# A change to a kernel

A Trainium2 kernel in raw Bass. Each change is traced through the code before it is run; then its result is given, and at the end why.

## The inputs

From the reference program:

~~~python
D_MODEL = 1024
BATCH = 1
SEQ = 256
DEPTH = 2
BLOCK = 128
HEAD_DIM = 64
N_HEADS_FOX = 16
N_HEADS_DIL = 16
WIDTH_FOX = N_HEADS_FOX * HEAD_DIM
WIDTH_DIL = N_HEADS_DIL * HEAD_DIM
DIL_PATTERNS = ((128, 1), (512, 4), (2048, 16))
N_HEADS_RET = 4
RET_QK_DIM = 256
RET_V_DIM = 512
RET_CHUNK = 128
ROT_BASE = 10000.0
EPS = 1e-6
NEG = -1e30
N_EVEN = (DEPTH + 1) // 2
N_ODD = DEPTH // 2
EVEN_IN = 4 * WIDTH_FOX + N_HEADS_FOX + 4 * WIDTH_DIL
EVEN_MIX = WIDTH_FOX + WIDTH_DIL
ODD_IN = 2 * N_HEADS_RET * RET_QK_DIM + 2 * N_HEADS_RET * RET_V_DIM
ODD_MIX = N_HEADS_RET * RET_V_DIM
f32 = jnp.float32
N_HEADS = 8
N_KV = 2
HPG = N_HEADS // N_KV
ATTN_W = N_HEADS * HEAD_DIM
KV_W = N_KV * HEAD_DIM
CONV_CH = D_MODEL - ATTN_W
CONV_W = 3
D_MIX = ATTN_W + CONV_CH
CMP_BLOCK = 32
CMP_STRIDE = 16
CMP_HIDDEN = 256
SEL_BLOCK = 64
SEL_TOPN = 16
WINDOW = 512
WIN_QBLOCK = 128
SEL_QCHUNK = 64
D_FF = 2816
N_EXPERTS = 8
TOP_K = 2
D_FF_EXPERT = 1408
N_DENSE = (DEPTH + 1) // 2
def setup_inputs(seed=0):
    out = dict(first_inputs(seed))
    for name, value in second_inputs(seed + 1).items():
        if name != "x":
            out[name + "_2"] = value
    return out
def setup_inputs(seed=0):
    import zlib
    import numpy as np
    out = dict(_drawn_inputs(seed))
    spreads = {}
    factors = {'even_norm': 4.29, 'cmp_pos_2': 4.638, 'cmp_b1_2': 8.0, 'cmp_b2_2': 8.0, 'odd_norm': 8.0}
    for name, (base, spread) in spreads.items():
        noise = np.random.default_rng([zlib.crc32(name.encode()), seed]).standard_normal(out[name].shape)
        drawn = base * np.exp(spread * noise) if base else spread * noise
        out[name] = jnp.asarray(drawn.astype(out[name].dtype))
    for name, factor in factors.items():
        out[name] = (out[name] * factor).astype(out[name].dtype)
    return out
~~~

## The kernel

This version passes the check below. Parts that the changes do not touch are left out, as marked.

~~~python
from contextlib import ExitStack
import numpy as np
import concourse.bass as bass
from concourse import mybir
P = 128
S = 256
NT = S // P
D = 1024
KD = D // P
SLOT = 2048
RING, RING_BEFORE = 3, 4
HD = 64
# ... lines 13 to 20 left out
NE = 8
# ... lines 22 to 60 left out
C_CAUSAL = C_NORM + KD
C_CMP = C_CAUSAL + 384
C_ROW = C_CMP + 2 * NCMP
C_RANK = C_ROW + 2
# ... lines 65 to 71 stand in the diff
O_COS = O_RET + RH * 384
O_SIN = O_COS + S
N_EXTRA = O_SIN + S
# ... lines 75 to 86 left out
def shape_constants():
    c = np.zeros((P, N_CONST), np.float32)
# ... lines 89 to 112 left out
    ang = inv[:, None] * np.arange(S, dtype=np.float32)[None, :]
    odd[:, O_COS:O_COS + S] = np.cos(ang.astype(np.float64))
# ... lines 115 to 120 stand in the diff
    return c, np.stack([even, odd])
class Ticks:
    def __init__(self, eng, sem):
        self.eng, self.sem, self.n = eng, sem, 0
# ... lines 125 to 127 left out
    def sync(self):
        self.eng.wait_ge(self.sem, self.n)
def build(nc, a, out):
    ctx = ExitStack()
    with ctx:
        def sb(name, shape, dt=F32):
            return ctx.enter_context(nc.sbuf_tensor(name, shape, dt))
        def sem(name):
            return ctx.enter_context(nc.semaphore(name))
        raw = [sb(f"raw{j}", [P, SLOT]) for j in range(RING_BEFORE)]
        raw_end = nc.sbuf_base
        w_hi = [sb(f"w_hi{j}", [P, SLOT], F32R) for j in range(RING)]
        w_lo = [sb(f"w_lo{j}", [P, SLOT], F32R) for j in range(RING)]
        for group, j in ((w_hi, 2), (w_lo, 3)):
            group.append(nc.alloc_sbuf_tensor_at(f"w_in_raw{j}", [P, SLOT], F32R, offset=raw_end - 4 * SLOT * (RING_BEFORE - j)))
        x_hi, x_lo = sb("x_hi", [P, KD, S], F32R), sb("x_lo", [P, KD, S], F32R)
# ... lines 144 to 147 left out
        const = sb("const", [P, N_CONST])
# ... lines 149 to 164 left out
        extra = sb("extra", [P, N_EXTRA])
        def view(at, shape):
            n = int(np.prod(shape))
            names = " ".join("abc"[:len(shape)])
            return arena[:, at:at + n].rearrange(f"p ({names}) -> p {names}", **dict(zip("abc", shape)))
# ... lines 170 to 202 left out
        hid = extra[:, 0:120].rearrange("p (a b c) -> p a b c", a=2, b=2)
        kc2 = extra[:, 120:150]
        hid_rows = y_spare[1][0:60, 12:14, :].rearrange("p a b -> p (a b)")
        soT = y_spare[1][:, 8:12, :]
        hid_v = extra[:, 512:1024].rearrange("p (m g h c) -> p m g h c", m=2, g=2, h=4)
        rows24 = prob[0:48, 0, 0:S]
        gates = extra[:, 288:336].rearrange("p (a b) -> p a b", a=NT)
        g_ps = [ctx.enter_context(nc.psum_tensor(f"g_ps{j}", [P, 512], F32)) for j in range(3)]
        a_ps = [ctx.enter_context(nc.psum_tensor(f"a_ps{j}", [P, 512], F32)) for j in range(4)]
        o_ps = ctx.enter_context(nc.psum_tensor("o_ps", [P, 512], F32))
        zero_col = sb("zero_col", [P, 1])
        f_acc = view(0, (NT, D))
        end_sum = tiny[:, 252:256].rearrange("p (t n) -> p t n", t=NT)
        end_eps, end_mean, end_bias, end_var = tiny[:, 251:252], tiny[:, 232:234], tiny[:, 234:236], tiny[:, 236:238]
        upto = view(6144, (NT, S))
        def rounded(name, at, shape):
            return nc.alloc_sbuf_tensor_at(name, [P, *shape], F32R, offset=at)
        sel = rounded("sel", arena_at + 4 * 6656, (NT, 2, P))
        back = rounded("back", arena_at + 4 * 7680, (2, S))
        o_hi = rounded("o_hi", arena_at + 4 * 2048, (2, D))
        o_lo = rounded("o_lo", prob_at + 4 * 1536, (2, D))
        t_hi, t_lo = (u.rearrange("p a b -> p (a b)")[:, FT * P:FT * P + NT * D].rearrange("p (a b) -> p a b", a=NT)
# ... lines 225 to 235 stand in the diff
        squares_to = y_spare[0][:, 8:16, :].rearrange("p a b -> p (a b)").rearrange("p (t d) -> p t d", t=NT)
# ... lines 237 to 239 left out
        oyT = view(0, (16, S))
# ... lines 241 to 246 left out
        ident = const[:, C_ID:C_ID + P]
# ... lines 248 to 269 left out
        r_sc, r_dec, r_out, r_norm, r_tr, r_hi, r_lo = (
            sem("r_" + n) for n in ("sc", "dec", "out", "norm", "tr", "hi", "lo"))
# ... lines 272 to 278 left out
        m_now, m_sel, m_x, m_xhi, m_xlo = (sem("m_" + n) for n in ("now", "sel", "x", "xhi", "xlo"))
        m_thi, m_tlo, m_ohi = (sem("m_" + n) for n in ("thi", "tlo", "ohi"))
        m_silu, m_hid = sem("m_silu"), sem("m_hid")
        m_tr, m_back, m_ytr, m_yhi, m_y, m_osb, m_sct, m_acc = (
# ... lines 283 to 289 stand in the diff
                                   + [(L_IN[l] + c, n) for l in range(DEPTH) for c, n in [(0, 5)] + sorted((c, 1) for c in (I_W1[-1], *I_U, *I_C, *I_B))])
# ... lines 291 to 297 left out
        oT2 = view(4096, (KD, S))
        def gate_even(u):
            return arena[:, 512 * u:512 * u + 512]
        def pairs_even(b):
# ... lines 302 to 305 left out
            return [dict(q=[q_[b0:b0 + 64, p, :] for b0 in (0, 64)], k=[k_[b0:b0 + 64, p, :] for b0 in (0, 64)],
                         v=[[v_[t][:, HD * h:HD * h + HD] for t in range(NT)] for h in (2 * p, 2 * p + 1)],
                         mask="dil" if b else "causal", fox=None if b else 2 * p, gate=None, group=p,
                         first=True, last=True, k_ready=copied(at_k + p // 2),
# ... lines 310 to 313 left out
        def pairs_sparse(l):
            jobs = []
            for p in range(NH // 2):
                g = p // 2
                ready = L_IN[l] + (I_KS, I_Q[1])[g]
                for br in range(2):
                    k, vv = [skd[b:b + 64, br, g, :] for b in (0, 64)], [sv[:, t, br, g * HD:(g + 1) * HD] for t in range(NT)]
                    jobs.append(dict(q=[sq[b:b + 64, p, :] for b in (0, 64)], k=k, v=[vv, vv], mask="causal", fox=None,
                                     gate=8 * (1 + br) + 2 * p, group=p, first=br == 0, last=br == 1,
                                     k_ready=(g_free[bank_of(ready)], g_nth[ready] + 1), v_ready=None))
            jobs.append(dict(mask="cmp", group=NH // 2, first=True, last=False, k_ready=(kc_done, l + 1),
                             v_ready=(g_free[kv_turn(l)[0]], kv_turn(l)[1] + 1)))
            return jobs
# ... lines 327 to 333 stand in the diff
            return eng.value_load(loops[0:1, 0:1], min_val=PAIRS - 1, max_val=2 * PAIRS - 1)
        T_BANK = (o_ps, a_ps[3])
# ... lines 336 to 356 left out
        def _(sp):
# ... lines 358 to 367 left out
            sp.dma_start(const[:, 0:C_CAUSAL], a["const"][:, 0:C_CAUSAL]).then_inc(ident_in, 16)
# ... lines 369 to 379 left out
            sp.dma_start(const[:, C_CAUSAL:N_CONST], a["const"][:, C_CAUSAL:N_CONST]).then_inc(const_in, 16)
# ... lines 381 to 397 left out
        def _(pool):
# ... lines 399 to 438 left out
            pool.dma_start(extra[:, 0:E_ALL], a["extra"][0][:, 0:E_ALL]).then_inc(extra_in, 16)
            pool.wait_ge(n_lo, 4)
            pool.dma_start(extra[:, G_AT:G_AT + D], a["gains"][0]).then_inc(odd_gain_in, 16)
# ... lines 442 to 445 left out
            pool.dma_start(extra[:, :], a["extra"][1]).then_inc(extra_in, 16)
# ... lines 447 to 456 left out
            for l in range(DEPTH):
# ... lines 458 to 462 left out
                if l:
                    pool.wait_ge(c_lo, 4)
                    pool.dma_start(upto[:, :, :], a["extra"][0][:, E_CUM:E_CUM + NT * S]
                                   .rearrange("p (a b) -> p a b", a=NT)).then_inc(upto_in, 16)
# ... lines 467 to 472 stand in the diff
                    for m in range(2, FT):
# ... lines 474 to 476 left out
                else:
# ... lines 478 to 483 stand in the diff
                    for t in range(NT):
# ... lines 485 to 490 left out
        def _(pe):
# ... lines 492 to 496 left out
            def mm32(ps, lhs, rhs, start=True, stop=True):
                return pe.matmul(ps, lhs, rhs, start=start, stop=stop, skip_group_check=True)
            def turned(ps, src):
                return pe.transpose(ps, src, ident)
# ... lines 501 to 551 left out
            def turn_rows_of(i, t, b):
                rows = z if i < 2 else x
                pe.wait_ge(n_h, 4 * i + 2 * t + b + 1)
                for j in range(4):
                    k = 4 * b + j
                    tr = turned(out_bank(t, b)[:, j * P:(j + 1) * P], rows[:, t, k * P:(k + 1) * P])
                tr.then_inc(n_tr, 1)
# ... lines 559 to 640 left out
            def attention(jobs, a0, outs_read, between, l_of=None):
# ... lines 642 to 668 left out
                def turn(i, jb):
                    n = a0 + i
                    pe.wait_ge(p_done, n + 1)
                    for h in range(2):
# ... lines 673 to 675 left out
                        if jb["mask"] == "cmp":
                            for t in range(NT):
                                tr = turned(ps[:, t * P:(t + 1) * P], pc[:, t, h * P:(h + 1) * P])
                        else:
                            for c in range(3):
                                tr = turned(ps[:, c * P:(c + 1) * P], pr[:, c * P:(c + 1) * P])
                        tr.then_inc(tr_done, 1)
                def values(i, jb):
# ... lines 684 to 689 left out
                    if jb["mask"] == "cmp":
                        two = cmp_banks(l_of)
# ... lines 692 to 743 left out
            for t in range(NT):
                tr = turned(a_ps[0][:, t * P:(t + 1) * P], tiny[:, 228 + t:229 + t].to_broadcast([P, P]))
            tr.then_inc(n_tr, 4)
# ... lines 747 to 796 left out
            for h in range(RH):
# ... lines 798 to 812 left out
                mm32(a_ps[2][:, :], sT[:, S:S + P], rv[:, 1, hv], False, True).then_inc(r_out, 1)
            def turn_outputs(b):
# ... lines 815 to 817 left out
                for j in range(2):
                    for t in range(NT):
                        k = 2 * b + j
                        tr = turned(T_BANK[b % 2][:, j * S + t * P:j * S + (t + 1) * P], rv[:, t, k * P:(k + 1) * P])
                tr.then_inc(r_tr, 1)
# ... lines 823 to 837 left out
            def feed_forward(s0):
                begin(3, token_part(3, s0), token_part(3, s0 + 1))
                for m in range(2, FT):
                    rows_slot(s0 + m)
                    if m == 2:
                        for j in range(2):
                            pe.wait_ge(g_free[(s0 + j) % 3], g_nth[s0 + j] + 1)
                            for t in range(NT):
                                tr = turned(o_ps[:, j * S + t * P:j * S + (t + 1) * P], part[:, j, t * P:(t + 1) * P])
                        tr.then_inc(ff_tr, 1)
# ... lines 848 to 879 left out
            for l in range(DEPTH):
# ... lines 881 to 888 left out
                for m in range(2):
                    for t in range(NT):
                        at = m * S + t * P
                        tr = turned(g_ps[bank_of(s0 + I_Q[0])][:, at:at + P], q_rows[:, t, m * P:(m + 1) * P])
                tr.then_inc(q_turned, 1)
# ... lines 894 to 963 left out
            for t in range(NT):
                for u in range(t + 1):
                    mm32(a_ps[1][:, 16 * t:16 * t + NE], upto[:, u, t * P:(t + 1) * P], on[u], u == 0, u == t)
            for u in range(NT):
                mm = mm32(a_ps[1][0:1, 32:32 + NE], upto[:, u, S - 1:S], on[u], u == 0, u == NT - 1)
            mm.then_inc(m_rank, 1)
            def gather(q, bank):
                for k in (0, 1):
                    for t in range(NT):
                        for half, src in enumerate((t_hi, t_lo)):
                            mm = mm32(bank[:, k * S:(k + 1) * S], src[:, t, (2 * q + k) * P:(2 * q + k + 1) * P],
                                      sel[:, t, :, :].rearrange("p e r -> p (e r)"),
# ... lines 976 to 982 left out
            def scatter(bank, t, n, e, start, stop):
                for half, src in enumerate((o_hi, o_lo)):
                    mm = mm32(bank[:, :], back[:, e, t * P:(t + 1) * P], src[:, e, n * 512:(n + 1) * 512],
                              start and half == 0, stop and half == 1)
# ... lines 987 to 993 stand in the diff
                for m in range(2):
                    tr = turned(a_ps[2 + u % 2][:, m * P:(m + 1) * P], hidden_of(u)[:, m, :])
                tr.then_inc(m_ytr, 1)
            def gate_up(i, earlier):
                pe.wait_ge(m_xlo, (4 if earlier else 2) + 4 * i)
                for u in range(UNITS):
# ... lines 1000 to 1002 left out
                    elif earlier:
                        pe.wait_ge(m_hid, UNITS * i)
                    for half in range(2):
                        s = MOE + 2 * u + half
                        pe.wait_ge(lo_done, s + 1 + 33 * i)
                        if not earlier and u == 0 and half == 1:
# ... lines 1009 to 1020 left out
                                              pick(w, lambda r: r[:, k, :]), half == 0 and k == 0, half == 1 and k == 3)
# ... lines 1022 to 1050 stand in the diff
                    return parts_mm(a_ps[2 * (m // 11) + n][:, :], (ym_hi[:, m, :], ym_lo[:, m, :]),
                                    pick(w, lambda r: r[:, k, n * 512:(n + 1) * 512]), m % 11 == 0, m % 11 == 10)
                pe.wait_ge(m_back, 1 + i)
                for c in range(UNITS - 2 if last else UNITS):
# ... lines 1055 to 1057 left out
                    for k in range(2):
                        for n in range(2):
                            mm = half_of(c, k, n)
                            if last and c == 0 and k == 0 and n == 0:
                                mm.then_inc(m_last, 1)
# ... lines 1063 to 1065 left out
                    if c in GATHER and not last:
                        q = GATHER.index(c)
                        if q == 0:
                            pe.wait_ge(m_sel, 8 + 4 * i)
# ... lines 1070 to 1079 stand in the diff
                for n in range(2):
                    for c in (UNITS - 2, UNITS - 1):
# ... lines 1082 to 1086 left out
                        elif c == UNITS - 1:
                            mm.then_inc(m_first, 1)
            banks = [[g_ps[0], g_ps[1]], [g_ps[2], o_ps]]
            gate_up(0, False)
            before = loops_of(pe)
            with pe.Fori(0, before) as i:
                down(i, False)
# ... lines 1094 to 1100 stand in the diff
        @block.scalar
        def _(act):
            own = Ticks(act, act_own)
            def split_hi(s, turn, slot):
# ... lines 1105 to 1110 left out
                act.activation(w_hi[w_place(s)][:, :], raw[PLACE[s]][:, :], ACT.Copy).then_inc(hi_done, 1)
            def ahead(s, turn=0):
                if s < MOE - RING_BEFORE:
                    split_hi(s + RING_BEFORE, turn, s + RING_BEFORE)
                elif s >= MOE - RING:
                    split_hi(s + RING, turn, s + RING + 33 * turn)
            def copy_slot(s, dst):
                act.wait_ge(used, s + 1)
                src = g_ps[bank_of(s)][:, :].rearrange("p (a b) -> p a b", a=2)
                act.activation(dst, src, ACT.Copy).then_inc(g_free[bank_of(s)], 1)
                ahead(s)
            def hi_x(i, t):
                for b in range(1 if i == 5 and t else 2):
                    act.wait_ge(n_tr, 4 * i + 2 * t + b + 1)
                    act.activation((x_cols if i == 5 else x_hi)[:, 4 * b:4 * b + 4, t * P:(t + 1) * P],
                                   out_bank(t, b)[:, :].rearrange("p (a b) -> p a b", a=4), ACT.Copy).then_inc(n_hi, 1)
            def attention(jobs, a0, between, group_copy=None):
# ... lines 1128 to 1140 left out
                def copy_odd(i):
# ... lines 1142 to 1144 left out
                    if jobs[i]["mask"] == "cmp":
                        for h in halves:
                            act.activation(pcT[:, h, :], a_ps[2 + h][:, 0:S], ACT.Copy).then_inc(pt_done[h], 1)
# ... lines 1148 to 1150 left out
                    for h in halves:
                        act.activation(probT[:, h, :], a_ps[2 + h][:, 0:384], ACT.Copy).then_inc(pt_done[h], 1)
# ... lines 1153 to 1192 left out
            for b in range(2):
                act.wait_ge(xT_in[b], 16)
                for k in range(4 * b, 4 * b + 4):
                    act.activation(y_hi[:, k, :], xT[:, k, :], ACT.Copy, scale=norm_col[:, k:k + 1]).then_inc(u_hi, 1)
                half = slice(b * SLOT // 2, (b + 1) * SLOT // 2)
                act.wait_ge((half_in[0], raw_in[0])[b], 16)
                act.activation(w_hi[0][:, half], raw[0][:, half], ACT.Copy).then_inc((half_hi, hi_done)[b], 1)
            for b in range(2):
                half = slice(b * SLOT // 2, (b + 1) * SLOT // 2)
                act.wait_ge((half_in[1], raw_in[1])[b], 16)
                act.activation(w_hi[1][:, half], raw[1][:, half], ACT.Copy).then_inc((half_hi, hi_done)[b], 1)
# ... lines 1204 to 1207 left out
            for b in range(2):
                act.wait_ge(zT_made, 4 * b + 4)
                act.activation(x_hi[:, 4 * b:4 * b + 4, :], xT[:, 4 * b:4 * b + 4, :], ACT.Copy).then_inc(n_hi, 2)
            act.wait_ge(small_in, 16)
            act.activation(small_hi, small_raw, ACT.Copy).then_inc(small_hi_done, 1)
# ... lines 1213 to 1218 left out
            act.activation(rows24, a_ps[0][0:48, 0:S], ACT.Copy).then_inc(rows_copied, 1)
# ... lines 1220 to 1239 left out
            act.activation(y_hi[:, 14:16, :], part[:, 1, :].rearrange("p (a b) -> p a b", a=2),
                           ACT.Copy).then_inc(y_last_hi, 1)
# ... lines 1242 to 1247 left out
            for m in range(8):
                if m % 2:
                    act.wait_ge(used, OD_V + m + 1)
                    for t in range(NT):
                        j = bank_of(OD_V + m - 1 + t)
                        act.activation(rv[:, t, (m - 1) * S:(m + 1) * S], g_ps[j][:, :], ACT.Copy).then_inc(g_free[j], 1)
# ... lines 1254 to 1269 left out
            def copy_turned(b):
                act.wait_ge(r_tr, b + 1)
                act.activation(oyT[:, 2 * b:2 * b + 2, :], T_BANK[b % 2][:, :].rearrange("p (a b) -> p a b", a=2),
                               ACT.Copy).then_inc(r_ev, 1)
# ... lines 1274 to 1296 left out
            for l in range(DEPTH):
# ... lines 1298 to 1300 left out
                act.activation(sv[:, :, :, :].rearrange("p t b d -> p t (b d)"), g_ps[j][:, :].rearrange("p (a b) -> p a b", a=2),
                               ACT.Copy).then_inc(g_free[j], 1)
                j = bank_of(s0 + I_Q[0])
                act.wait_ge(used, s0 + I_Q[0] + 1)
                act.activation(q_rows, g_ps[j][:, :].rearrange("p (a b) -> p a b", a=2), ACT.Copy).then_inc(q_copied, 1)
                act.wait_ge(narrow_full, 2 + l)
                act.activation(rows24, a_ps[0][0:48, 0:S], ACT.Copy).then_inc(rows_copied, 1)
# ... lines 1308 to 1310 left out
                act.activation(sq[:, 0:2, :], g_ps[j][:, :].rearrange("p (a b) -> p a b", a=2), ACT.Copy).then_inc(g_free[j], 1)
                act.wait_ge(xc_made, 4 * (l + 1))
                act.activation(xs[:, :, 0, :], xc_all, ACT.Copy).then_inc(xc_hi_done, 1)
# ... lines 1314 to 1343 left out
                def between(i):
                    if i == STEP_GELU:
                        gelus()
                    for m in L_STEPS.get(i, ()):
# ... lines 1348 to 1351 left out
                        if m == I_B[1]:
                            for j in range(2):
                                s = s0 + I_B[j]
                                act.wait_ge(g_free[bank_of(s)], g_nth[s] + 1)
                                act.activation(y_hi[:, 4 + 2 * j:6 + 2 * j, :],
                                               part[:, j, :].rearrange("p (a b) -> p a b", a=2), ACT.Copy).then_inc(c_hi, 1)
                        if m == I_W1[-1]:
                            act.wait_ge(used, s0 + m + 1)
                            act.activation(hid_rows, g_ps[kv_turn(l)[0]][0:60, :], ACT.Copy).then_inc(hid_copied, 1)
                        ahead(s0 + m)
                def group_copy(g):
                    act.activation(soT[:, g, :], o_ps[:, 0:S], ACT.Copy).then_inc(s_out, 1)
                attention(pairs_sparse(l), A_L[l], between, group_copy)
                for j in range(2):
                    act.wait_ge(s_sum, 2 * l + j + 1)
                    act.activation(y_hi[:, 2 * j:2 * j + 2, :], soT[:, 2 * j:2 * j + 2, :], ACT.Copy).then_inc(s_hi, 1)
# ... lines 1368 to 1370 left out
                for t in range(NT):
# ... lines 1372 to 1374 left out
                    if l:
                        act.wait_ge(n_h, 4 * i + 2 * t + 2)
                        act.activation(t_hi[:, t, :], x[:, t, :], ACT.Copy).then_inc(m_thi, 1)
# ... lines 1378 to 1388 left out
                if l == 0:
# ... lines 1390 to 1393 left out
                    for m in range(2, FT):
                        hidden(m)
                        if m == 2:
                            act.wait_ge(ff_tr, 1)
                            act.activation(y_hi[:, 0:2, :], o_ps[:, :].rearrange("p (a b) -> p a b", a=2),
                                           ACT.Copy).then_inc(ff_hi, 1)
# ... lines 1400 to 1406 left out
                else:
                    def next_x(q, count, bank=o_ps):
                        act.wait_ge(m_x, count)
                        act.activation(x_hi[:, 2 * q:2 * q + 2, :], bank[:, :].rearrange("p (a b) -> p a b", a=2),
                                       ACT.Copy).then_inc(m_xhi, 1)
# ... lines 1412 to 1415 left out
                    def y_high(u, i):
                        act.wait_ge(m_ytr, u + 1 + UNITS * i)
                        act.activation(ym_hi[:, 2 * u:2 * u + 2, :],
                                       a_ps[2 + u % 2][:, 0:S].rearrange("p (a b) -> p a b", a=2), ACT.Copy).then_inc(m_yhi, 1)
                    def gate_up(i):
# ... lines 1421 to 1431 stand in the diff
                            act.activation(gate_of_unit(u), unit_half(u, 0), ACT.Silu).then_inc(m_silu, 1)
                            ahead(s + 1, i)
                    def down(i, last):
# ... lines 1435 to 1442 stand in the diff
                                q = GATHER.index(c)
# ... lines 1444 to 1458 stand in the diff
                    with act.Fori(0, before) as i:
                        down(i, False)
                        gate_up(i + 1)
                    down(before, True)
                    unread = y_spare[0][:, :, :].rearrange("p a b -> p (a b)")[:, FT * P:FT * P + NT * D].rearrange("p (a b) -> p a b", a=NT)
                    for t in range(NT):
                        act.wait_ge(e_mean, t + 1)
                        act.activation(unread[:, t, :], x[:, t, :], ACT.Square, bias=end_bias[:, t:t + 1], scale=D ** -0.5,
                                       accum_out=end_var[:, t:t + 1]).then_inc(e_var, 1)
        @block.vector
        def _(dve):
# ... lines 1470 to 1656 left out
            def router():
                on, on1, on2, lg = t3(16), t3(32), t3(48), t3(112)
                flat = prob[:, :, :].rearrange("p a b -> p (a b)")
                above, equal = (flat[:, c:c + NT * NE * NE].rearrange("p (t e o) -> p t e o", t=NT, e=NE) for c in (512, 640))
                earlier = flat[:, 768:768 + NE * NE].rearrange("p (e o) -> p e o", e=NE)
# ... lines 1662 to 1669 left out
                chain(lambda: dve.tensor_tensor(equal, other, mine, ALU.is_equal),
                      lambda: dve.tensor_tensor(equal, equal, earlier.unsqueeze(1).to_broadcast(pair), ALU.mult),
# ... lines 1672 to 1675 left out
                own(dve.tensor_scalar(on2, place, 1.0, None, ALU.is_equal))
# ... lines 1677 to 1679 left out
                chain(lambda: dve.tensor_tensor(gate, a_ps[1][:, 0:32].rearrange("p (a b) -> p a b", a=2)[:, :, 0:NE], on, ALU.mult),
                      lambda: dve.tensor_scalar(ranks[:, 0, :, 0:NE], gate, -1.0, None, ALU.add),
                      lambda: dve.tensor_reduce(most, a_ps[1][0:1, 32:32 + NE], AX.X, ALU.max))
# ... lines 1683 to 1687 left out
                      lambda: dve.tensor_reduce(mx[1], lg, AX.X, ALU.max))
                dve.tensor_tensor(tiny[:, 98:100], mx[1], mx[0], ALU.subtract).then_inc(m_d, 1)
# ... lines 1690 to 1695 stand in the diff
                      lambda: dve.reciprocal(w1_, den),
                      lambda: dve.tensor_tensor(w2_, w1_, tiny[:, 100:102], ALU.mult),
                      lambda: dve.tensor_tensor(on1, on1, wide(w1_), ALU.mult),
                      lambda: dve.tensor_tensor(on2, on2, wide(w2_), ALU.mult))
# ... lines 1700 to 1706 stand in the diff
                chain(lambda: dve.tensor_scalar(most, most, P + 0.5, float(PAIRS), ALU.is_gt, ALU.mult),
                      lambda: dve.tensor_scalar(loops[0:1, 1:2], most, 1.0 / PAIRS, 1.0, ALU.mult, ALU.add))
                dve.tensor_scalar(loops[0:1, 0:1], most, float(PAIRS - 1), None, ALU.add).then_inc(m_loops, 1)
            def select(at, count):
                if count is None:
                    chain(lambda: dve.tensor_copy(ranks_now[:, 0, :, :], ranks[:, 0, :, at]))
                else:
                    dve.tensor_copy(ranks_now[:, :, :, :], ranks[:, :, :, at]).then_inc(m_now, 1)
                    dve.wait_ge(m_now, 1 + count)
                iota = const[:, C_IOTA:C_IOTA + P]
                for t in range(NT):
                    for e in range(2):
                        r = ranks_now[:, 0, t, e:e + 1]
                        dve.tensor_scalar(sel[:, t, e, :], iota, r, None, ALU.is_equal).then_inc(m_sel, 1)
            def attention(jobs, a0, group_out, between, before={}):
                most, total = tiny[:, 0:16], tiny[:, 16:32]
                def largest_blocks(i, jb):
                    for h in range(2):
                        src = a_ps[h][:, 0:8 * NCMP].rearrange("p (t q c) -> p t q c", t=2, q=4)
                        to = pc_heads.rearrange("p (t q h) c -> p t q h c", t=2, q=4)[:, :, :, h, :]
                        mask = const[:, C_CMP:C_CMP + 2 * NCMP].rearrange("p (t c) -> p t c", t=2)
# ... lines 1728 to 1740 left out
                def largest(i, jb):
# ... lines 1742 to 1745 left out
                    table = {"causal": const[:, C_CAUSAL:C_CAUSAL + 384], "dil": extra[:, E_DIL:E_DIL + 384]}[jb["mask"]]
# ... lines 1747 to 1867 left out
            def outputs_to(o):
                return lambda g: dve.tensor_copy(o[:, g, :], o_ps[:, 0:S]).then_inc(o_free, 1)
# ... lines 1870 to 1947 left out
            for l in range(DEPTH):
# ... lines 1949 to 2036 left out
                for j in range(2):
                    two = soT[:, 2 * j:2 * j + 2, :]
                    dve.tensor_tensor(two, banks[j][:, :].rearrange("p (a b) -> p a b", a=2), two, ALU.add).then_inc(s_sum, 1)
# ... lines 2040 to 2079 left out
                def next_x(q, count, bank=o_ps):
# ... lines 2081 to 2092 left out
                def gate_up(i, earlier):
# ... lines 2094 to 2106 stand in the diff
                        if u >= 4:
                            dve.wait_ge(m_ytr, u - 3 + UNITS * i)
                        elif earlier:
# ... lines 2110 to 2112 left out
                        if u == 2 and not earlier:
                            gate_weights()
                def down(i, last):
                    for c in range(UNITS):
                        if c < 2:
                            y_low(UNITS - 2 + c, i)
# ... lines 2119 to 2125 stand in the diff
                        if c in GATHER and not last:
# ... lines 2127 to 2137 stand in the diff
                        dve.wait_ge(m_ohi, 2 * e + n + 1 + 4 * i)
                        dve.scalar_tensor_tensor(o_lo[:, e, cols], a_ps[2 * e + n][:, :], gate_of[:, e:e + 1],
                                                 o_hi[:, e, cols].bitcast(F32), ALU.mult, ALU.subtract).then_inc(m_osb, 1)
                gate_up(0, False)
                before = loops_of(dve)
                with dve.Fori(0, before) as i:
                    down(i, False)
                    gate_up(i + 1, True)
                down(before, True)
                banks = [[g_ps[0], g_ps[1]], [g_ps[2], o_ps]]
# ... lines 2148 to 2150 left out
                def mean_of(t):
                    own.sync()
                    dve.tensor_scalar(end_bias[:, t:t + 1], end_sum[:, t, 0:1], end_sum[:, t, 1:2], -D ** -1.5,
                                      ALU.add, ALU.mult).then_inc(e_mean, 1)
# ... lines 2155 to 2161 stand in the diff
                for t in range(NT):
                    gathered(t, 0)
# ... lines 2164 to 2191 left out
def expert_slots(wg, wu, wd):
    gu = np.stack([wg.reshape(KD, P, FT, P), wu.reshape(KD, P, FT, P)], 3)
    up = []
    for u in range(FT // 2):
        two = gu[:, :, 2 * u:2 * u + 2].transpose(1, 0, 2, 3, 4)
# ... lines 2197 to 2199 left out
def lay_out(i):
# ... lines 2201 to 2217 left out
        order = sorted([(m, taps_in[j]) for j, m in enumerate((*I_U, *I_C, *I_B))] + [(m, w1[j]) for j, m in enumerate(I_W1)],
                       key=lambda pair: pair[0])
# ... lines 2220 to 2235 left out
    for l in range(DEPTH):
        for kind in range(2):
            vec[:, V_POS + 32 * l + 16 * kind:V_POS + 32 * l + 16 * kind + 16] = tiles(i["cmp_pos_2"][l, kind])
            vec[:, V_B1 + 4 * l + 2 * kind:V_B1 + 4 * l + 2 * kind + 2] = tiles(i["cmp_b1_2"][l, kind])
            two = i["cmp_w2_2"][l, kind].reshape(2, P, HD).transpose(1, 0, 2)
            w2[l, :, kind, :, :HD] = two
            if kind == 0:
                w2[l, :, kind, :, HD:] = two
# ... lines 2244 to 2247 left out
    const, extra = shape_constants()
    const[:, C_NORM:C_NORM + KD] = tiles(i["even_norm"][0])
    return {
        "x": i["x"][0], "xT": np.ascontiguousarray(i["x"][0].T.reshape(KD, P, S).transpose(1, 0, 2)), "w": np.concatenate(w), "const": const, "extra": extra, "vec": vec, "w2": w2,
        "small": np.ascontiguousarray(np.concatenate(small, 1).reshape(KD, P, NSMALL).transpose(1, 0, 2)),
        "gains": np.ascontiguousarray(np.broadcast_to(
            np.stack([i["odd_norm"][0], i["final_norm"]])[:, None], (2, P, D))),
        "rows": np.ascontiguousarray(np.broadcast_to(np.array(pick)[:, :, None], (5, 2, P, D))),
    }
def kernel(**inputs):
    import concourse.bacc as bacc
    from concourse.bass_utils import run_bass_kernel_spmd
    arrays = lay_out(inputs)
# ... lines 2261 to 2266 stand in the diff
    return r.results[0]["out_dram"]
~~~

## The check

Each version is built for the chip and then run in the instruction-level simulator with its race detector on. The run must end, and the outputs must be finite and agree with the reference within bounds. A version can fail by a data race, a semaphore race, a deadlock, NaN or inf, wrong values, a read of memory that it has not written, or a refusal by the build. The simulator fills memory that was never written with NaN and refuses most reads of bytes that still belong to an earlier tile.

## Change 1, to the kernel above

~~~diff
--- before.py
+++ after.py
@@ -65,7 +65,9 @@
 C_IOTA = C_RANK + NE
 C_FOLD = C_IOTA + P
 C_FOLD30 = C_FOLD + 24
-N_CONST = C_FOLD30 + 30
+C_TOKEN = C_FOLD30 + 30
+C_PART = C_TOKEN + 2
+N_CONST = C_PART + 1
 E_DIL = 0
 E_CUM = E_DIL + 384
 O_RET = 0
@@ -115,6 +117,9 @@
     odd[:, O_SIN:O_SIN + S] = np.sin(ang.astype(np.float64))
     c[:, C_RANK:C_RANK + NE] = NE - np.arange(NE)
     c[:, C_IOTA:C_IOTA + P] = np.arange(P)
+    for i in range(NT):
+        c[:, C_TOKEN + i] = P + 2 * (i * P + p)
+    c[:, C_PART] = p
     for part in range(2):
         c[24 * part:24 * part + 24, C_FOLD:C_FOLD + 24] = np.eye(24)
         c[30 * part:30 * part + 30, C_FOLD30:C_FOLD30 + 30] = np.eye(30)
@@ -225,11 +230,16 @@
                       for u in (y_hi[:, :, :], y_lo[:, :, :]))
         ym_hi, ym_lo = (u.rearrange("p a b -> p (a b)")[:, 0:FT * P].rearrange("p (a b) -> p a b", a=FT)
                         for u in (y_hi[:, :, :], y_lo[:, :, :]))
-        gate_of = extra[:, 408:410]
+        gate_of = extra[:, 448:450]
+        row_of = sb("row_of", [P, 2], mybir.dt.int32)
+        o_rows = view(2048, (2, D))
+        o_table = a["table"]
+        def choice_rows(k):
+            return o_table[P:P + 2 * S, :].rearrange("(t p k) d -> p t k d", p=P, k=2)[:, :, k, :]
         router_w = view(7168, (KD, NE))
         x_cols = view(2048, (KD, S))
-        ranks = extra[:, 336:400].rearrange("p (a b c) -> p a b c", a=2, b=NT)
-        ranks_now = extra[:, 400:408].rearrange("p (a b c) -> p a b c", a=2, b=NT)
+        ranks = extra[:, 336:432].rearrange("p (a b c) -> p a b c", a=3, b=NT)
+        ranks_now = extra[:, 432:444].rearrange("p (a b c) -> p a b c", a=3, b=NT)
         loops = sb("loops", [1, 2], mybir.dt.int32)
         xT = view(0, (KD, S))
         norm_col = const[:, C_NORM:C_NORM + KD]
@@ -283,7 +293,8 @@
             sem("m_" + n) for n in ("tr", "back", "ytr", "yhi", "y", "osb", "sct", "acc"))
         m_first, e_mean, e_var = sem("m_first"), sem("e_mean"), sem("e_var")
         q_copied, q_turned = sem("q_copied"), sem("q_turned")
-        m_last = sem("m_last")
+        m_last, m_turn_sel = sem("m_last"), sem("m_turn_sel")
+        table_clear, table_rows, sums_in = sem("table_clear"), sem("table_rows"), sem("sums_in")
         out_done, half_in = sem("out_done"), [sem("half_in0"), sem("half_in1")]
         added, squared = sem("added"), sem("squared")
         g_slots = [s for a0, n in ([(0, 32), (40, 24), (91, 22)]
@@ -327,7 +338,6 @@
         def spans(jb):
             return ((0, P), (P, S))
         UNITS = FT // 2
-        SCATTER_AFTER = {1: 0, 3: 1}
         TURN_SEL_AFTER = 5
         def loops_of(eng):
             eng.wait_ge(m_loops, 1)
@@ -467,6 +477,9 @@
                     pool.dma_start(router_w, a["small"][:, :, HF:HF + NE]).then_inc(upto_in, 16)
                     pool.wait_ge(s_lo, 4)
                     pool.memset(f_acc[:, :, :], 0.0).then_inc(m_acc, 1)
+                    pool.wait_ge(m_acc, 1)
+                    for k in range(2):
+                        pool.dma_start(choice_rows(k), f_acc[:, :, :]).then_inc(table_clear, 16)
                 two_roots()
                 if l == 0:
                     load_both_rows(4)
@@ -478,6 +491,18 @@
                     pool.wait_ge(n_h, 4 * 5 + 4)
                     pool.wait_ge(m_thi, 1)
                     pool.tensor_tensor(t_lo[:, 0, :], x[:, 0, :], t_hi[:, 0, :].bitcast(F32), ALU.subtract).then_inc(m_tlo, 1)
+                    before = loops_of(pool)
+                    with pool.Fori(0, before) as i:
+                        for e in range(2):
+                            pool.wait_ge(m_ohi, 2 * e + 2 + 4 * i)
+                            pool.wait_ge(table_clear, 32)
+                            pool.indirect_dma_start(o_table[:, :], bass.IndirectOffsetOnAxis(row_of[:, e:e + 1], 0),
+                                                    o_rows[:, e, :], None).then_inc(table_rows, 16)
+                    pool.wait_ge(table_rows, 32 * before)
+                    pool.wait_ge(table_clear, 32)
+                    pool.dma_start(f_acc[:, :, :], choice_rows(0)).then_inc(sums_in, 16)
+                    pool.wait_ge(sums_in, 16)
+                    pool.dma_start(f_acc[:, :, :], choice_rows(1), accum_op=ALU.add).then_inc(sums_in, 16)
                     pool.wait_ge(m_last, 1)
                     pool.dma_start(end_rows.rearrange("p (a d) -> p a d", a=2),
                                    a["rows"][4].rearrange("a p d -> p a d")).then_inc(rows_in, 16)
@@ -987,7 +1012,7 @@
                 return mm
             def turn_hidden(u, i, earlier):
                 if u == 0 and earlier:
-                    pe.wait_ge(m_osb, 4 * i)
+                    pe.wait_ge(m_ohi, 4 * i)
                 if u >= 2:
                     pe.wait_ge(m_y, u - 1 + UNITS * i)
                 pe.wait_ge(m_hid, u + 1 + UNITS * i)
@@ -1022,29 +1047,14 @@
                         mm.then_inc(used, 1)
                     if u >= 1:
                         turn_hidden(u - 1, i, earlier)
-                    if earlier and u in SCATTER_AFTER:
-                        t = SCATTER_AFTER[u]
-                        if t == 0:
-                            pe.wait_ge(m_osb, 4 * i)
-                        else:
-                            pe.wait_ge(m_acc, 4 * i - 1)
-                        for n in range(2):
-                            for e in range(2):
-                                mm = scatter(a_ps[n], t, n, e, e == 0, e == 1)
-                        mm.then_inc(m_sct, 1)
                     if u == TURN_SEL_AFTER:
-                        if earlier:
-                            pe.wait_ge(m_acc, 1 + 4 * i)
-                        else:
+                        if not earlier:
                             pe.wait_ge(m_now, 1)
                         for e in range(2):
                             for t in range(NT):
-                                mm32(a_ps[1][:, 2 * e:2 * e + 1], sel[:, t, e, :].bitcast(F32),
-                                     ranks_now[:, 1, t, e:e + 1], t == 0, t == NT - 1)
-                        for e in range(2):
-                            for t in range(NT):
-                                tr = turned(o_ps[:, e * S + t * P:e * S + (t + 1) * P], sel[:, t, e, :].bitcast(F32))
-                        tr.then_inc(m_tr, 1)
+                                mm = mm32(a_ps[1][:, 2 * e:2 * e + 2], sel[:, t, e, :].bitcast(F32),
+                                          ranks_now[:, 1:3, t, e], t == 0, t == NT - 1)
+                        mm.then_inc(m_tr, 1)
             def down(i, last):
                 def half_of(c, k, n):
                     m, w = 2 * c + k, weights(MOE + FT + c, (2, D))
@@ -1070,10 +1080,15 @@
                         else:
                             pe.wait_ge(m_xlo, 4 + q + 4 * i)
                         gather(q, o_ps)
+                    if last and c == 2:
+                        for e in range(2):
+                            for t in range(NT):
+                                tr = turned(o_ps[:, e * S + t * P:e * S + (t + 1) * P], sel[:, t, e, :].bitcast(F32))
+                        tr.then_inc(m_turn_sel, 1)
                 if not last:
                     return
                 pe.wait_ge(m_hid, UNITS + UNITS * i)
-                pe.wait_ge(m_osb, 2 + 4 * i)
+                pe.wait_ge(m_osb, 2)
                 for t in range(NT):
                     for n in range(2):
                         scatter(banks[t][n], t, n, 0, True, False)
@@ -1094,7 +1109,7 @@
                 gate_up(i + 1, True)
             down(before, True)
             for n in range(2):
-                pe.wait_ge(m_osb, 3 + n + 4 * before)
+                pe.wait_ge(m_osb, 3 + n)
                 for t in range(NT):
                     mm = scatter(banks[t][n], t, n, 1, False, True)
                 mm.then_inc(m_sct, 1)
@@ -1421,11 +1436,6 @@
                         for u in range(UNITS):
                             s = MOE + 2 * u
                             ahead(s, i)
-                            if u == TURN_SEL_AFTER + 1:
-                                act.wait_ge(m_tr, 1 + i)
-                                act.activation(gate_of, a_ps[1][:, 0:4].rearrange("p (a b) -> p a b", a=2)[:, :, 0], ACT.Copy)
-                                act.activation(back[:, :, :], o_ps[:, :].rearrange("p (a b) -> p a b", a=2),
-                                               ACT.Copy).then_inc(m_back, 1)
                             if u >= 2:
                                 y_high(u - 2, i)
                             act.wait_ge(used, s + 2 + 33 * i)
@@ -1435,8 +1445,11 @@
                         for c in range(UNITS):
                             if c < 2:
                                 y_high(UNITS - 2 + c, i)
+                            if last and c == 4:
+                                act.wait_ge(m_turn_sel, 1)
+                                act.activation(back[:, :, :], o_ps[:, :].rearrange("p (a b) -> p a b", a=2), ACT.Copy)
                             if c == 6:
-                                high_out(0, i)
+                                high_out(0, i, last)
                             if not (last and c >= 8):
                                 ahead(MOE + FT + c, i)
                             if c in GATHER and not last:
@@ -1444,15 +1457,16 @@
                                 next_x(q, 5 + q + 4 * i)
                         high_out(1, i, last)
                     def high_out(e, i, last=False):
-                        if not last:
+                        ends_alone = last and e == 1
+                        if not ends_alone:
                             act.wait_ge(used, MOE + FT + (6 if e == 0 else 11) + 33 * i)
                         act.wait_ge(m_back, 1 + i)
                         for n in range(2):
-                            if last and n == 0:
+                            if ends_alone and n == 0:
                                 act.wait_ge(m_first, 1)
-                            elif last:
+                            elif ends_alone:
                                 act.wait_ge(used, MOE + FT + 11 + 33 * i)
-                            act.activation(o_hi[:, e, n * 512:(n + 1) * 512], a_ps[2 * e + n][:, :], ACT.Copy,
+                            act.activation((o_hi if last else o_rows)[:, e, n * 512:(n + 1) * 512], a_ps[2 * e + n][:, :], ACT.Copy,
                                            scale=gate_of[:, e:e + 1]).then_inc(m_ohi, 1)
                     gate_up(0)
                     before = loops_of(act)
@@ -1690,6 +1704,11 @@
             def gate_weights():
                 on1, on2 = t3(32), t3(48)
                 own(dve.tensor_scalar(ranks[:, 0, :, NE:2 * NE], gate, -1.0 - P, None, ALU.add))
+                for t in range(NT):
+                    for half in range(2):
+                        own(dve.tensor_scalar(ranks[:, 2, t, half * NE:(half + 1) * NE], on2[:, t, :],
+                                              const[:, C_TOKEN + t:C_TOKEN + t + 1], None, ALU.add))
+                own.sync()
                 dve.wait_ge(m_exp, 1)
                 w1_, w2_, den = tiny[:, 102:104], tiny[:, 104:106], tiny[:, 106:108]
                 chain(lambda: dve.tensor_scalar(den, tiny[:, 100:102], 1.0, None, ALU.add),
@@ -1700,7 +1719,7 @@
                 for half in range(2):
                     own(dve.tensor_tensor(ranks[:, 1, :, half * NE:(half + 1) * NE], on1, on2, ALU.add))
                 own.sync()
-                dve.tensor_copy(ranks_now[:, 1, :, :], ranks[:, 1, :, 0:2]).then_inc(m_now, 1)
+                dve.tensor_copy(ranks_now[:, 1:3, :, :], ranks[:, 1:3, :, 0:2]).then_inc(m_now, 1)
             most = tiny[0:1, 110:111]
             gate = tiny[:, 0:2 * NE].rearrange("p (t e) -> p t e", e=NE)
             def round_counts():
@@ -2094,13 +2113,13 @@
                     for u in range(UNITS):
                         s = MOE + 2 * u
                         ahead(s, i)
-                        if earlier and u - 1 in SCATTER_AFTER:
-                            t = SCATTER_AFTER[u - 1]
-                            dve.wait_ge(m_sct, 2 * i - 1 + t)
-                            dve.wait_ge(m_acc, 4 * i - 3)
-                            for n in range(2):
-                                fa = f_acc[:, t, n * 512:(n + 1) * 512]
-                                dve.tensor_tensor(fa, fa, a_ps[n][:, :], ALU.add).then_inc(m_acc, 1)
+                        if u == TURN_SEL_AFTER + 1:
+                            dve.wait_ge(m_tr, 1 + i)
+                            if earlier:
+                                dve.wait_ge(table_rows, 32 * i)
+                            two = a_ps[1][:, 0:4].rearrange("p (a b) -> p a b", a=2)
+                            own(dve.tensor_scalar(row_of[:, :], two[:, :, 1], const[:, C_PART:C_PART + 1], None, ALU.max))
+                            dve.tensor_copy(gate_of, two[:, :, 0]).then_inc(m_back, 1)
                         if u >= 2:
                             y_low(u - 2, i)
                         dve.wait_ge(m_silu, u + 1 + UNITS * i)
@@ -2119,7 +2138,7 @@
                         if c == 0 and not last:
                             dve.wait_ge(m_tr, 1 + i)
                             select(bass.ds(2 * i + 2, 2), 1 + i)
-                        if c == 6:
+                        if last and c == 6:
                             low_out(0, i)
                         if not (last and c >= 8):
                             ahead(MOE + FT + c, i)
@@ -2127,11 +2146,11 @@
                             q = GATHER.index(c)
                             next_x(q, 5 + q + 4 * i)
                     if last:
-                        dve.wait_ge(m_acc, 1 + 4 * i)
+                        dve.wait_ge(sums_in, 32)
                         for t in range(NT):
                             own(dve.scalar_tensor_tensor(x[:, t, :], x[:, t, :], ALPHA, f_acc[:, t, :], ALU.mult, ALU.add))
                         own.sync()
-                    low_out(1, i)
+                        low_out(1, i)
                 def low_out(e, i):
                     for n in range(2):
                         cols = slice(n * 512, (n + 1) * 512)
@@ -2155,7 +2174,7 @@
                     own(dve.tensor_scalar(end_mean[:, t:t + 1], end_sum[:, t, 0:1], end_sum[:, t, 1:2], -1.0 / D,
                                           ALU.add, ALU.mult))
                 def scattered(n):
-                    dve.wait_ge(m_sct, 2 * before + 1 + n)
+                    dve.wait_ge(m_sct, 1 + n)
                     own(dve.tensor_tensor(tiny[:, 238 + n:239 + n], const[:, 0:1], const[:, 1:2], ALU.add))
                 dve.wait_ge(rows_in, ROWS_IN[6])
                 scattered(0)
@@ -2261,6 +2280,7 @@
     nc = bacc.Bacc("TRN2", target_bir_lowering=False, num_devices=1,
                    dynamic_dma_scratch_size=8192)
     aps = {k: nc.dram_tensor(k + "_dram", v.shape, F32, kind="ExternalInput").ap() for k, v in arrays.items()}
+    aps["table"] = nc.dram_tensor("table_dram", (P + 2 * S, D), F32, kind="Internal").ap()
     out = nc.dram_tensor("out_dram", (1, S, D), F32, kind="ExternalOutput").ap()
     build(nc, aps, out)
     r = run_bass_kernel_spmd(nc, [{k + "_dram": v for k, v in arrays.items()}], core_ids=[0])
~~~

### Trace

1. The hunks in order:
- Constants: `C_TOKEN` (2 columns) and `C_PART` (1 column) are added to `const`.
- `shape_constants` fills them with `P + 2 * (i * P + p)` and `p`.
- Views: `gate_of` is at `extra` 448:450, `ranks` at 336:432, `ranks_now` at 432:444. New: `row_of` int32, `o_rows` over arena 2048:4096, and `o_table` in DRAM with `choice_rows`.
- Semaphores: `m_turn_sel`, `table_clear`, `table_rows`, `sums_in`.
- `SCATTER_AFTER` is removed.
- Pool: the zeroed `f_acc` goes to both choice views. Each trip has two indirect DMAs into `o_table`. Then come the loads and the accumulate into `f_acc`.
- PE: `turn_hidden` waits on `m_ohi`, the in-loop scatters go, the sel matmul takes two columns, and the transposes move to the last `down`.
- Act: `back` moves to the last `down`, and `high_out` writes `o_rows` or `o_hi`.
- DVE: `gate_weights` fills `ranks[:, 2]`; `row_of` and `gate_of` are formed on DVE; `low_out` runs only in the last pass; waits are renumbered.
- Host: `table` of `(P + 2 * S, D)` = 640 rows.

2. Do the `extra` slices overlap? `ranks` is 3·2·16 = 96 columns, 336 to 432. `ranks_now` is 3·2·2 = 12, ending at 444. `gate_of` ends at 450, below `hid_v` at 512, and `gates` ends at 336. The printed load of `extra[:, :]` covers 408:450 too; further tenants of 408:450 would be in lines left out.

3. Are the row numbers right? `on2 + C_TOKEN` gives 128 + 2·token + k, with k = 1 for the second choice, if `p` is the partition index; its definition is left out. The sums precede `own.sync()` and the later `on2 * w2`, so `on2` is still the 0/1 result of `is_equal`. The largest row is 128 + 511 = 639, inside 640. `"(t p k) d"` puts k fastest, which matches. A slot with no token has an all-zero `sel` column, so its matmul gives 0 and `ALU.max` with `C_PART` sends it to row p.

4. Is the PE matmul sound? `ranks_now[:, 1:3, t, e]` is [128, 2] and the output is `a_ps[1][:, 2 * e:2 * e + 2]`. The start of e = 1 clears the bank's written bits, not the data, and e = 0 is already finished, so columns 0:2 survive. Integers up to 639 times one-hot fp32 convert to int32 exactly. DVE reads PSUM, which is legal, and writes int32 to SBUF.

5. What replaces the removed PE waits on `m_osb` and `m_acc`? In `gate_up(i + 1)`, `turn_hidden` waits `m_ohi >= 4 * (i + 1)`, so all four act reads of `a_ps[0..3]` are over before a transpose uses `a_ps[2]` and before u = 5 writes `a_ps[1]`. DVE no longer reads those banks in the loop apart from the two columns, and PE's `down` waits `m_back`, which follows that read. `ranks_now` is covered by `pe.wait_ge(m_sel, 8 + 4 * i)` in `down`, since `select` copies it before the comparisons and waits for `m_now`.

6. Can act overwrite `o_rows` while a scatter reads it? Trip 0: the scatters follow `m_ohi` 2 and 4. In `gate_up(1)`, DVE waits `table_rows >= 32` before it writes `row_of` and raises `m_back` to 2; act's `high_out(0, 1)` waits `m_back >= 2`. Trip 3 has the same shape, with 96 before its `m_back` of 4. The last pass writes `o_hi`, the same bytes, after `m_back >= 1 + before`, hence after `32 * before`. `row_of` and `gate_of` are protected too: DVE's `table_rows` wait covers the scatters' reads of `row_of`, and for `gate_of` `m_tr` follows the `m_ohi` wait. Only full counts of `table_rows` are used, so the Trainium skill's warning about partial DMA counts on a shared semaphore does not bite.

7. Do two scatters collide in DRAM? Take trip 0. Pool waits `m_ohi >= 2` and issues e = 0, then waits `m_ohi >= 4` and issues e = 1. Act's second `high_out` waits `used` and `m_back`, neither of which follows `table_rows`. Thus nothing requires the e = 0 DMA to have landed. Each of the two experts' blocks has 128 slots. There are 512 assignments over 8 experts, 64 on average, so in nearly any draw both have empty high slots. If both have 64 tokens, partitions 64..127 have `row_of` = 64..127 in both columns. Both DMAs then write table rows 64..127, 4 KiB each.

8. Could the queue order them? The Trainium skill's DMA page says two DMAs on one engine or queue are not ordered in their writes, and nothing orders different engines; the completion semaphore is the order. `pool.wait_ge(table_clear, 32)` between them concerns the clear, already complete. Trip to trip is closed by the chain in step 6; inside a trip nothing closes it. The rows 0..127 are never read by `choice_rows`, which begins at P, so the values are unharmed, but the write-write pair stands.

9. Other DRAM order: the clears are awaited at 32; the reads follow `table_rows >= 32 * before`; the accumulate follows `sums_in >= 16`; DVE waits 32. Accumulate is issued from Pool, as the Trainium skill's DMA page requires.

10. Does the last pass hang? PE transposes after c = 2; act waits `m_turn_sel` at c = 4 and has split the needed slots by then. `o_ps` was drained by `next_x`, covered by the `m_xlo` wait in `gate_up`. `m_osb` rises to 4 only in the last pass, matching 2 and 3 + n; `m_sct` gives 1 and 2. DVE's wait for `sums_in` depends on trips already issued, and Pool's `m_last` wait comes after, so no cycle appears.

11. Weighing: addresses, values and waits look consistent. The unresolved fault is the pair of unordered writes to the shared spill rows, in the first trip already. It harms no value, and a detector that ignores such writes would not report it. The forecast is a data race on `o_table`.

Verdict before the run: it fails with a data race (chance of passing: 40 in 100).

### Result

The version failed with a data race.

~~~text
RaceCondition: Single-core race (core 0)
WRITE(table_dram) without proper synchronization with prior op WRITE(table_dram) that updates table_rows to 16, but this WRITE only waited on table_rows >= 0. Both are SDMA packets (numbered per (queue, engine) ring, over the whole run, in the order their producers registered them): prior is packet #19 on SWDGE queue 0 (qPoolDynamic) engine 8; current is packet #20 on SWDGE queue 0 (qPoolDynamic) engine 8: same ring (engine 8), but no packet from #19 up to (not including) #20 carries DMB or WB, and a bit on the later packet itself orders nothing before it. Remedy: DMB or WB on the earlier pack [cut]
Prior Instruction I-1148 :  PL DMACopy out=[dt.float32@table_dram_set:[[1024, 640], [1, 1024]]] in=[dt.float32@arena_set+2048:[[8192, 128], [1, 1024]], dt.int32@row_of_set:[[2, 128], [1, 1]], R[Pool_last_index_1146]] queue=qPoolDynamic mode=Copy oob_is_err=True cce_op=AluOpType.bypass single_packet=False ant_dge_precooked=False  update:S[table_rows]+=16
Current Instruction I-1155 :  PL DMACopy out=[dt.float32@table_dram_set:[[1024, 640], [1, 1024]]] in=[dt.float32@arena_set+3072:[[8192, 128], [1, 1024]], dt.int32@row_of_set+1:[[2, 128], [1, 1]], R[Pool_last_index_1153]] queue=qPoolDynamic mode=Copy oob_is_err=True cce_op=AluOpType.bypass single_packet=False ant_dge_precooked=False  update:S[table_rows]+=16
~~~

## Trying a fix

Steps 7 and 8 found it: I-1148 (packet #19) raises table_rows to 16, yet I-1155 (#20) awaits 0 of it. Each scatter must await its predecessors, 16 * e + 32 * i. Likewise miscounted: own(...) for row_of repeats in Fori, while its Python count likely advances once.

~~~diff
--- before.py
+++ after.py
@@ -496,4 +496,5 @@
                         for e in range(2):
                             pool.wait_ge(m_ohi, 2 * e + 2 + 4 * i)
+                            pool.wait_ge(table_rows, 16 * e + 32 * i)
                             pool.wait_ge(table_clear, 32)
                             pool.indirect_dma_start(o_table[:, :], bass.IndirectOffsetOnAxis(row_of[:, e:e + 1], 0),
@@ -2119,5 +2120,5 @@
                                 dve.wait_ge(table_rows, 32 * i)
                             two = a_ps[1][:, 0:4].rearrange("p (a b) -> p a b", a=2)
-                            own(dve.tensor_scalar(row_of[:, :], two[:, :, 1], const[:, C_PART:C_PART + 1], None, ALU.max))
+                            dve.tensor_scalar(row_of[:, :], two[:, :, 1], const[:, C_PART:C_PART + 1], None, ALU.max)
                             dve.tensor_copy(gate_of, two[:, :, 0]).then_inc(m_back, 1)
                         if u >= 2:
~~~

Every scatter now follows the full count of all earlier ones, and a DMA in flight needs nothing further from Pool, so no deadlock arises. Without `own`, a later `own.sync()` cannot pass early on surplus loop increments; the `m_back` increment on the following DVE copy still covers `row_of`, as the removed act pair did for `gate_of`. The remaining risk is another fault behind the first, in the tail or in left-out lines. Chance of passing: 73 in 100.

The patched version passed the check.

The pass bears out the fault that the trace found; it was not run on a chip. The patch cures it by real order and gives up overlap of a trip's two scatters. "Each scatter must await its predecessors" is too wide: for e = 0, step 6's chain already supplies the order. Removing `own` rests on a guess at the left-out lines 125 to 127, and no run tested it alone.

## Why change 1 failed

The rule, which the message and step 8 share: a later write is not ordered after an earlier one by their ring alone. A wait for the earlier DMA's full completion count orders it. Before the change no scatter wrote DRAM: in the loop PE scattered into `a_ps`, and DVE, after waits on `m_sct` and `m_acc`, added the sums to `f_acc`.

On a chip, real rows of the two scatters are distinct (one per token and choice). Only the spill rows 0 to 127, from `ALU.max` with `C_PART`, can be written twice, and `choice_rows` starts at row `P`. By the code this collision alone would leave the outputs unharmed; not run on a chip.

The trace in hindsight. Steps 7 and 8 decided it, and they hold. The count in the message places the pair in the first trip, since only the run's first scatter takes `table_rows` to 16.

Recounted: 128 + 511 = 639, 336 + 96 + 12 = 444, 512 assignments over 8 experts = 64. Step 7's equal split is an illustration; the message prints the whole table as the output of both DMAs, so it does not show whether a shared row was needed.

Step 3 rested on the left-out definition of `p`, step 2 on left-out tenants of `extra`. Step 5's statement that DVE reads those banks in the loop only for the two columns is too narrow: `two` takes four columns, and the body of `y_low`, which may read `a_ps[2 + u % 2]`, is left out; PE's wait on `m_y` before the next transpose would cover that read.

Step 11 calls the waits consistent, but the trace did not ask whether `own(...)` inside `dve.Fori` keeps its Python count in step with the semaphore. `Ticks` is partly left out, and the runs do not separate that question from the race.

The failing run settles step 11's doubt: the detector does not ignore such writes. It stopped before step 9's reads and accumulate and step 10 could be tested; the pass of the patched version agrees with both steps.

To carry over. When several DMAs may write the same bytes of one DRAM tensor, check that each is ordered after the earlier ones' completion, for example by its own wait on their full completion count or through a chain of waits; a wait on the data's producer that does not itself follow that completion, or on an earlier clear, does not order the writes.
